# A change to a kernel

A Trainium2 kernel in raw Bass. Each change is traced through the code before it is run; then its result is given, and at the end why.

## The inputs

From the reference program:

~~~python
D_MODEL = 1024
BATCH = 1
SEQ = 256
DEPTH = 2
GRID_W = 64
CTX_LEN = 256
EPS = 1e-6
N_MOD = 9
DN_HEADS = 4
DN_HEAD_DIM = 128
DN_WIDTH = DN_HEADS * DN_HEAD_DIM
CONV_WIDTH = 3
DN_CHUNK = 64
DIFF_HEADS = 4
DIFF_QK_DIM = 64
DIFF_V_DIM = 2 * DIFF_QK_DIM
DIFF_WIDTH = DIFF_HEADS * DIFF_V_DIM
Q_BLOCK = 128
ROPE_BASE = 10000.0
RET_HEADS = 8
RET_KEY_DIM = D_MODEL // RET_HEADS
RET_VALUE_DIM = 2 * RET_KEY_DIM
RET_V_WIDTH = RET_HEADS * RET_VALUE_DIM
RET_CHUNK = 64
D_FF = 2816
N_AB_LAYERS = (DEPTH + 1) // 2
N_RET_LAYERS = DEPTH // 2
AB_SIZES = [DN_WIDTH] * 4 + [2 * DN_HEADS] * 2 + [DIFF_WIDTH] * 3
AB_IN = sum(AB_SIZES)
RET_SIZES = [RET_HEADS * RET_KEY_DIM] * 2 + [RET_V_WIDTH] * 2
RET_IN = sum(RET_SIZES)
kernel_name = "hybrid_deltanet_diffattn_retention_macaron_dit"
F32 = jnp.float32
~~~

The reference program's inputs, by name, type and shape:

~~~text
x: float32 [1, 256, 1024]
c: float32 [1, 1024]
ctx: float32 [1, 256, 1024]
c_ctx: float32 [1024]
ada_w: float32 [2, 1024, 9216]
ada_b: float32 [2, 9216]
norm_w: float32 [2, 3, 1024]
final_norm_w: float32 [1024]
ffn_w_in: float32 [2, 2, 1024, 5632]
ffn_w_out: float32 [2, 2, 2816, 1024]
ab_w_in: float32 [1, 1024, 3600]
ab_conv_w: float32 [1, 3, 1536]
dn_A_log: float32 [1, 2, 4]
dn_dt_bias: float32 [1, 2, 4]
dn_norm_w: float32 [1, 128]
diff_lambda: float32 [1, 4, 64]
diff_subln_w: float32 [1, 128]
ab_w_out: float32 [1, 1024, 1024]
ret_w_in: float32 [1, 1024, 6144]
ret_decay_logit: float32 [1, 2, 8]
ret_w_out: float32 [1, 2048, 1024]
~~~

## The kernel

This version passes the check below. Parts that the changes do not touch are left out, as marked.

~~~python
import math
import numpy as np
import concourse.bass as bass
from concourse import mybir
F32 = mybir.dt.float32
F32R = mybir.dt.float32r
BF16 = mybir.dt.bfloat16
ALU = mybir.AluOpType
ACT = mybir.ActivationFunctionType
AX = mybir.AxisListType
P = 128
D = 1024
KD = D // P
SEQ = 256
T = 2 * SEQ
NT = T // P
FF = 2816
NF = FF // P
FA, FB = 12, 10
DNH, DFH, RH = 4, 4, 8
EPS = 1e-6
LAMBDA_INIT = 0.8 - 0.6 * math.exp(0.0)
NADA = 2 * 9 * KD
CTX, LAT = slice(0, SEQ), slice(SEQ, T)
NEG = -1.0e30
LEVELS = 7
C_ID, C_ONE, C_TRIF, C_TRIB, C_CUTF, C_CUTB = range(6)
# ... lines 28 to 51 left out
    ahead = (np.arange(3 * P)[None, :] - P - np.arange(P)[:, None]).astype(f32)
# ... lines 53 to 60 left out
        self.sem, self.n, self.i, self.k = sem, 0, 0, 0
    def inc(self, instruction, by=1):
# ... lines 63 to 67 left out
        self.i, self.k, self.at = i, k, self.n
# ... lines 69 to 76 left out
def build(nc, a):
    sems = {}
    def sem(name):
        if name not in sems:
            sems[name] = nc.alloc_semaphore(name)
        return sems[name]
# ... lines 83 to 85 left out
    def put(name, shape, dt=F32, at=None):
        size = int(np.prod(shape[1:])) * (2 if dt == BF16 else 4)
        if at is None:
            at = cursor[0]
            cursor[0] += (size + 31) // 32 * 32
            assert cursor[0] <= end, (name, cursor[0], end)
        return nc.alloc_sbuf_tensor_at(name, shape, dt, offset=at), at
    x, _ = put("x", [P, KD, T])
    h_parts, at_h = put("h_parts", [P, 2, KD, T], F32R)
    h_lo, h_hi = h_parts[:, 0], h_parts[:, 1]
    first_squares, _ = put("first_squares", [P, KD, T], at=at_h)
    w_raw = [put(f"w_raw{i}", [P, 2048])[0] for i in range(2)]
    w_hi, w_lo = [None, None], [None, None]
    w_hi[0], at_ring = put("w_hi0", [P, 2048], F32R)
    w_lo[0], _ = put("w_lo0", [P, 2048], F32R)
    w_hi[1], _ = put("w_hi1", [P, 2048], F32R)
    w_lo[1], _ = put("w_lo1", [P, 2048], F32R)
    ada_w, at_ada = put("ada_w", [P, 2, D])
    silu_c, _ = put("silu_c", [P, 2, D])
    ada_product, _ = put("ada_product", [P, D], BF16)
    at_r = cursor[0]
    cursor[0] += 72 * 1024
    sil, at_sil = put("sil", [P, 2, T])
    prod, at_prod = put("prod", [P, 2, T])
# ... lines 110 to 116 stand in the diff
    vecs, _ = put("vecs", [P, 8])
    gate_in, _ = put("gate_in", [P, 2, 32])
    small, _ = put("small", [P, 512])
    hid_parts, _ = put("hid_parts", [P, 2, FA, T], F32R, at=at_r)
    hid_lo, hid_hi = hid_parts[:, 0], hid_parts[:, 1]
    ada00, _ = put("ada00", [P, KD, 2, D], at=at_r)
    w_hi.append(put("w_hi2", [P, 2048], F32R, at=at_r + 56 * 1024)[0])
    w_lo.append(put("w_lo2", [P, 2048], F32R, at=at_r + 48 * 1024)[0])
    idle_tile, _ = put("idle_tile", [P, T], BF16, at=at_r + 64 * 1024)
    one_column, _ = put("one_column", [P, 1], at=at_r + 65 * 1024)
    c_cols = small[:, 440:440 + 2 * KD]
    KB = 1024
    dn, _ = put("dn", [P, 4, DNH, T], at=at_r)
    df, _ = put("df", [P, 2 * DFH, T], at=at_r + 32 * KB)
    df_v, _ = put("df_v", [P, NT, DFH, P], at=at_r + 56 * KB)
    df_o, _ = put("df_o", [P, NT, DFH, P], at=at_r + 64 * KB)
    k_tok, _ = put("k_tok", [P, NT, DNH, P], at=at_r + 32 * KB)
    v_tok, _ = put("v_tok", [P, NT, DNH, P], at=at_r + 40 * KB)
    k_sq, _ = put("k_sq", [P, NT, DNH, P], at=at_r + 48 * KB)
    q_sq, _ = put("q_sq", [P, DNH, T], at=at_r + 16 * KB)
# ... lines 137 to 140 left out
        s0 = spots[10 * c:10 * c + 10]
# ... lines 142 to 155 left out
    levels, _ = put("levels", [P, LEVELS * P], at=at_ring + 28 * KB)
    g_rest, g_exps = (small[:, n:n + 64].rearrange("p (w n) -> p w n", w=2) for n in (160, 224))
    dn_o, _ = put("dn_o", [P, NT, DNH, P], at=at_r + 16 * KB)
    y_dn, _ = put("y_dn", [P, DNH, T], at=at_r)
    o_sq, _ = put("o_sq", [P, NT * DNH, P], at=at_r + 8 * KB)
    df_sq, _ = put("df_sq", [P, NT * DFH, P], at=at_r)
    y_df, _ = put("y_df", [P, DFH, T], at=at_h + 24 * KB)
    rq, _ = put("rq", [P, RH, SEQ], at=at_r)
    rk, _ = put("rk", [P, RH, T], at=at_r + 8 * KB)
    rv, _ = put("rv", [P, NT, 2 * D], at=at_r + 24 * KB)
    rg, _ = put("rg", [P, RH, 2, 256], at=at_r + 56 * KB)
    ry_span, _ = put("ry_span", [P, 4, 16, SEQ], F32R, at=at_r + 8 * KB)
    ry_parts = ry_span[:, 0:4:3]
    ry_lo, ry_hi = ry_span[:, 0], ry_span[:, 3]
    rc, _ = put("rc", [P, 8 * SEQ], at=at_ada)
    r_decay = [put(f"r_decay{i}", [P, 6 * P], at=(at_ada + 8 * KB, at_h)[i])[0] for i in range(2)]
# ... lines 172 to 177 stand in the diff
        return const[:, i * P:(i + 1) * P]
    ident, ones = c_(C_ID), c_(C_ONE)
    def over(ap, n):
        return ap.unsqueeze(1).to_broadcast([P, n, ap.shape[1]])
# ... lines 182 to 184 left out
    def run(name, n, elems, source):
        s0 = sum(r[2] for r in runs)
        runs.append((name, s0, n, elems, source))
    def ffn_runs(j):
        def up(f0):
            return lambda r: a["w_up"][j, bass.ds(f0 + r, 1)].rearrange("a p n -> (a p) n")
        def down(f0, nf):
            return lambda r: a["w_down"][j, bass.ds(r, 1), :, f0 * P:(f0 + nf) * P].rearrange("a p n -> (a p) n")
        run(f"up{j}a", FA, 2048, up(0))
        run(f"down{j}a", KD, FA * P, down(0, FA))
        run(f"up{j}b", FB, 2048, up(FA))
        run(f"down{j}b", KD, FB * P, down(FA, FB))
# ... lines 197 to 206 left out
    run("retg", 8, 2048, tiles("w_ret_t", 0))
    run("retq", 4, 2048, tiles("w_ret", 0))
# ... lines 209 to 221 stand in the diff
            with eng.Fori(0, looped) as i:
                for t, k in tallies:
                    t.enter(i, k)
                for b in range(2):
                    r = skip + 2 * i + b
                    body(s0 + r, (s0 + skip + b) % 2, r, ELEMS[s0 + skip + b])
                for t, k in tallies:
                    t.leave(looped)
            first = skip + 2 * looped
        else:
            first = skip
        for r in range(first, n):
            s = s0 + r
            body(s, s % 2, r, ELEMS[s + 2] if s + 2 < STEPS else 0)
    raw_ready = [sem(f"raw_ready{i}") for i in range(2)]
    hi_ready = sem("hi_ready")
    lo_ready = sem("lo_ready")
    step_done = sem("step_done")
    acc_free = sem("acc_free")
    silu_done = sem("silu_done")
    lat_copied, lat_product = sem("lat_copied"), sem("lat_product")
    hidden_hi = sem("hidden_hi")
    hidden_lo = sem("hidden_lo")
    sq_ready = sem("sq_ready")
    sq_added = sem("sq_added")
    ssq_done = sem("ssq_done")
    root_done = sem("root_done")
    inverse_done = sem("inverse_done")
    rstd_done = sem("rstd_done")
    mod_ready = sem("mod_ready")
    normed = sem("normed")
    shifted = sem("shifted")
    h_hi_done = sem("h_hi_done")
    h_lo_done = sem("h_lo_done")
    ada_ready = [sem(f"ada_ready{i}") for i in range(2)]
# ... lines 257 to 263 stand in the diff
    chunks_before = {n: KD * i for i, n in enumerate(whole)}
    seam_before = {n: i for i, n in enumerate(SEAMS)}
    squares_before, count = {"n00": 0}, 0
    for n in norms[1:]:
        squares_before[n] = count
        count += TAIL if n in SEAMS else KD
    seam_made, seam_placed, seam_squared = sem("seam_made"), sem("seam_placed"), sem("seam_squared")
    seam_summed, seam_rooted, seam_inverse, seam_spread = (sem(f"seam_{n}") for n in ("summed", "rooted", "inverse", "spread"))
# ... lines 272 to 274 left out
    def stream(cols):
        return 0 if cols == CTX else 1
    def token_tiles(cols):
# ... lines 278 to 287 stand in the diff
    const_loaded, mod_loaded, mod_biased = sem("const_loaded"), sem("mod_loaded"), sem("mod_biased")
    x_loaded = [sem(f"x_loaded{i}") for i in range(KD // 2)]
    ada00_ready = [sem(f"ada00_ready{k}") for k in range(KD)]
    idle_set, even_squared, odd_squared = sem("idle_set"), sem("even_squared"), sem("odd_squared")
    pair_summed = sem("pair_summed")
# ... lines 293 to 298 stand in the diff
        def scale_and_shift(k):
            sp.dma_start(first_weights(k), a["ada00"][k]).then_inc(ada00_ready[k], 16)
        sp.dma_start(c_cols, a["c_cols"]).then_inc(c_cols_loaded, 16)
        for i in range(KD // 2):
            sp.dma_start(x[:, 2 * i:2 * i + 2], a["xT"][:, 2 * i:2 * i + 2]).then_inc(x_loaded[i], 16)
        weights(0)
        scale_and_shift(0)
        sp.dma_start(silu_c[:, 0, :], a["c_ctx"].partition_broadcast(P)).then_inc(c_loaded, 16)
        sp.dma_start(silu_c[:, 1, :], a["c"][0, :].partition_broadcast(P)).then_inc(c_loaded, 16)
# ... lines 308 to 311 left out
        for name, s0, n, elems, source in runs:
            def load(s, slot, r):
                sp.wait_ge(lo_ready, s - 1)
                src = source(r)
                sp.dma_start(w_raw[slot][:, 0:elems], src).then_inc(raw_ready[slot], 16)
            first = 2 if s0 == 0 else 0
            m = (n - first) // 2
            if m >= 2:
                with sp.Fori(0, m) as i:
                    for b in range(2):
                        load(s0 + first + 2 * i + b, (s0 + first + b) % 2, first + 2 * i + b)
# ... lines 323 to 333 stand in the diff
            if wait:
                pool.wait_ge(ada_dot, 2 * t - 2)
# ... lines 336 to 339 left out
        for dst, key in ((conv_w[:], "conv_w"), (vecs[:, 0:1], "dn_norm"), (vecs[:, 1:2], "subln")):
            pool.dma_start(dst, a[key]).then_inc(loaded, 16)
        pool.dma_start(const[:, 2 * P:], a["const"][:, 2 * P:]).then_inc(loaded, 16)
        pool.dma_start(gate_in[:, 0, :], a["a_log"][0, :].partition_broadcast(P)).then_inc(loaded, 16)
        pool.dma_start(gate_in[:, 1, :], a["dt_bias"][0, :].partition_broadcast(P)).then_inc(loaded, 16)
        pool.dma_start(small[:, 0:16], a["ret_decay"][0, :].partition_broadcast(P)).then_inc(loaded, 16)
        pool.dma_start(small[:, 64:320], a["lam"][0, :].partition_broadcast(P)).then_inc(loaded, 16)
# ... lines 347 to 353 left out
        with pool.Fori(0, (NADA - ADA_BEFORE_DN) // 2) as i:
            for b in range(2):
# ... lines 356 to 371 stand in the diff
                act.activation(sil[:, slot, :].rearrange("p (u t) -> p u t", u=2), ps[:, 2 * slot:2 * slot + 2, CTX],
                               ACT.Copy).then_inc(lat_copied, 1)
            else:
                act.activation(sil[:, slot, 0:n], ps[:, 2 * slot, cols], ACT.Silu).then_inc(silu_done, 1)
            if ahead and not (isinstance(s, int) and s == 0):
                split_hi(act, s + 2, slot, ahead)
            act.wait_ge(acc_free, s + 3)
# ... lines 379 to 386 stand in the diff
            if ahead:
                split_hi(act, s + 2, slot, ahead)
        walk(act, name, body)
    def adds_before(norm):
        return 1 + sum(TAIL - 1 if n in SEAMS else KD - 2 for n in norms[1:norms.index(norm)])
# ... lines 392 to 400 left out
    warm_root, _ = put("warm_root", [P, 1])
    warmed = sem("warmed")
    SEAM = (NRM, NRM + 1)
    def act_down_norm(act, name, norm, cols):
        s0 = R[name][1]
        def body(s, slot, r, ahead):
            if norm in SEAMS and isinstance(r, int) and r >= TAIL:
                if r == TAIL:
                    act_seam(act, norm, s0 + TAIL)
                return
            if isinstance(r, int) and r == KD - 1:
                act.activation(warm_root[:], vecs[:, 2:3], ACT.Sqrt).then_inc(warmed, 1)
            if ahead:
                split_hi(act, s + 2, slot, ahead)
            act.wait_ge(acc_free, s + 3)
            act_square(act, norm, r, slot, cols)
        walk(act, name, body, skip=2)
# ... lines 418 to 428 left out
        def root(half):
            t = token_tiles(SEAMS[norm][half])
            act.wait_ge(seam_summed, done + half + 1)
            act.activation(norm_columns(norm, 0, 0)[:, t.start:t.stop], ps[:, SEAM[half], t.start:t.stop], ACT.Sqrt,
                           bias=vecs[:, 2:3], scale=1.0 / D).then_inc(seam_rooted, 1)
# ... lines 434 to 454 left out
    def act_seam_shift(act, norm, half, c):
        cols = SEAMS[norm][half]
        act.wait_ge(seam_scaled, seam_count(norm, half, KD) + c + 1)
        act.activation(h_hi[:, c, cols], scaled_part(c, cols), ACT.Identity,
                       bias=mod[:, norms.index(norm), 1, stream(cols), c:c + 1]).then_inc(seam_hi, 1)
# ... lines 460 to 466 stand in the diff
        def one(c, b):
            act.wait_ge(normed, base_c + c + 1)
            if norm == "n00":
                act.wait_ge(scale_made, c + 1)
                act.activation(mod[:, 0, 0, :, c], ps[:, 5 + c % 2, 0:2], ACT.Identity, bias=mod_tmp[:, 0, c:c + 1],
                               scale=norm_g[:, 0, c:c + 1])
                if c:
                    act.wait_ge(first_dot, 2 * c)
                act.activation(mod[:, 0, 1, :, c], mcol[:, :, c] if c else ps[:, 5, P:P + 2], ACT.Identity,
                               bias=mbias[:, c:c + 1]).then_inc(first_mod, 1)
# ... lines 477 to 479 left out
            for st, cols in live(norm):
                last = act.activation(sil[:, b, cols], prod[:, b, cols], ACT.Identity,
# ... lines 482 to 500 left out
            for b in range(2):
                one(2 * i + 2 + b, b)
# ... lines 503 to 509 stand in the diff
        act.dma_start(mbias[:], a["mbias"]).then_inc(mod_loaded, 16)
        act.dma_start(norm_g[:], a["norm_g"]).then_inc(mod_loaded, 16)
        act.wait_ge(sem("eps_set"), 1)
        act.activation(warm_root[:], vecs[:, 2:3], ACT.Sqrt).then_inc(warmed, 1)
        for r in range(0, KD, 2):
            act.wait_ge(x_loaded[r // 2], 16)
            act.activation(first_squares[:, r], x[:, r], ACT.Square).then_inc(even_squared, 1)
# ... lines 517 to 535 left out
        act_plain(act, "down2a")
        act_up(act, "up2b", ALL)
        act_down_norm(act, "down2b", "n11", ALL)
# ... lines 539 to 550 stand in the diff
        dve.tensor_tensor(w_lo[parts_of(s, slot)][:, 0:elems], w_raw[slot][:, 0:elems],
                          w_hi[parts_of(s, slot)][:, 0:elems].bitcast(F32), ALU.subtract).then_inc(lo_ready, 1)
    def ada_tile(dve, t, slot):
# ... lines 554 to 559 left out
    ada_next = [0]
    def dve_up(dve, name, cols, ada):
        u0, t0 = ups_before[name], ada_next[0]
# ... lines 563 to 569 stand in the diff
                    split_lo(dve, s + 2, slot, ahead)
                dve.wait_ge(silu_done, u0 + r + 1)
                dve.wait_ge(hidden_lo, u0 + r - 1)
                dve.tensor_tensor(prod[:, slot, 0:n], sil[:, slot, 0:n], sil[:, slot, n:2 * n], ALU.mult) \
                   .then_inc(lat_product, 1)
            else:
                dve.wait_ge(silu_done, u0 + r + 1)
                if not (isinstance(r, int) and u0 + r < 2):
                    dve.wait_ge(hidden_lo, u0 + r - 1)
                dve.tensor_tensor(prod[:, slot, 0:n], sil[:, slot, 0:n], ps[:, 2 * slot + 1, cols], ALU.mult) \
                   .then_inc(acc_free, 1)
# ... lines 581 to 592 stand in the diff
        total = streams[-1][1].stop - streams[0][1].start
        def body(s, slot, r, ahead):
            if norm and not (isinstance(r, int) and (r < 2 or norm in SEAMS and r > TAIL)):
                dve.wait_ge(sq_ready, squares_before[norm] + r)
                dve.wait_ge(sq_added, adds_before(norm) + r - 2)
                dve.tensor_tensor(sil[:, 0, 0:total], sil[:, 0, 0:total], prod[:, 1 - slot, 0:total], ALU.add) \
                   .then_inc(sq_added, 1)
            if not (norm in SEAMS and isinstance(r, int) and r >= TAIL):
                dve.wait_ge(step_done, s + 1)
# ... lines 602 to 606 left out
            for n, (st, cols) in enumerate(parts):
# ... lines 608 to 610 left out
                    order_v.wait_by(dve)
                last = dve.scalar_tensor_tensor(out=xc, in0=ps[:, 2 * slot, cols],
# ... lines 613 to 619 stand in the diff
        walk(dve, name, body, skip=2 if norm else 0, tallies=() if streams is BOTH else ((order_v, 2),))
        ada_next[0] += R[name][2] if ada else 0
# ... lines 622 to 639 left out
        def scale(half, c):
            dve_seam_scale(dve, norm, half, c, s6)
        def low(half, c):
            dve_seam_low(dve, norm, half, c)
# ... lines 644 to 678 left out
        cols = SEAMS[norm][half]
# ... lines 680 to 691 left out
        cols = SEAMS[norm][half]
# ... lines 693 to 697 left out
    def dve_mod(dve, norm):
        k = norms.index(norm)
        t = 3 * KD * k
        def bias(m):
            return over(mbias[:, t + m * KD:t + (m + 1) * KD], 2)
        dve.wait_ge(ada_dot, 2 * (t + 3 * KD))
        order_v.inc(dve.tensor_tensor(mod_tmp[:], mcol[:, :, t + KD:t + 2 * KD], bias(1), ALU.add))
        order_v.wait_by(dve)
        order_v.inc(dve.scalar_tensor_tensor(out=mod[:, k, 0], in0=mod_tmp[:], scalar=1.0,
                                             in1=over(norm_g[:, k, :], 2), op0=ALU.add, op1=ALU.mult))
        dve.tensor_tensor(mod[:, k, 1], mcol[:, :, t:t + KD], bias(0), ALU.add).then_inc(mod_ready, 1)
        order_v.wait_by(dve)
    def dve_gate(dve, norm):
        k = norms.index(norm)
        t = 3 * KD * k + 2 * KD
        dve.wait_ge(ada_dot, 2 * (t + KD))
        order_v.inc(dve.tensor_tensor(mod_tmp[:], mcol[:, :, t:t + KD], over(mbias[:, t:t + KD], 2), ALU.add))
        order_v.wait_by(dve)
        order_v.inc(dve.tensor_scalar(mod[:, k, 2], mod_tmp[:], 1.0 if k % 3 == 1 else 0.5, None, ALU.mult))
        order_v.wait_by(dve)
    def norm_columns(norm, t0, at):
        first = 320 + 16 * norms.index(norm) + at
        return small[:, first + t0:first + NT]
    def dve_inverse(dve, norm, t0):
        dve.wait_ge(root_done, whole.index(norm) + 1)
        dve.reciprocal(norm_columns(norm, t0, 8), norm_columns(norm, t0, 0)).then_inc(inverse_done, 1)
    def dve_modulate(dve, norm):
        base_c, cols = chunks_before[norm], streams_of(norm)
# ... lines 726 to 747 left out
    ONLY = ((1, LAT),)
    def vector_program(dve):
        dve.memset(vecs[:, 2:3], EPS).then_inc(sem("eps_set"), 1)
        dve.memset(vecs[:, 3:4], 0.0).then_inc(sq_added, 1)
        for slot in range(2):
# ... lines 753 to 778 left out
        def low(c):
            dve.wait_ge(h_hi_done, c + 1)
            dve.tensor_tensor(h_lo[:, c], sil[:, c % 2], h_hi[:, c].bitcast(F32), ALU.subtract).then_inc(h_lo_done, 1)
# ... lines 782 to 823 left out
        dve_up(dve, "up2b", ALL, 0)
        dve_mod(dve, "n11")
# ... lines 826 to 847 stand in the diff
            lo = w_lo[slot][:, off + k * P:off + (k + 1) * P]
            pe.matmul(out, lo, rhs_hi(k), start=first and k == 0, stop=False)
# ... lines 850 to 852 left out
    def pe_ready(pe, s):
        pe.wait_ge(lo_ready, s + 1)
        pe.wait_ge(acc_free, s + 1)
    def joint_products(pe, out, slot, off, parts, start, stop):
        pe.matmul(out, w_hi[slot][:, off:off + P], parts, start=start, stop=stop, skip_group_check=True)
        return pe.matmul(out[:, LAT], w_lo[slot][:, off:off + P], parts[:, 1], start=False, stop=stop,
                         skip_group_check=True)
    def pair_products(pe, s, slot, cols, norm=None, freed=None):
        pe.wait_ge(lo_ready, s + 1)
        pe.wait_ge(acc_free, s + 1 if freed is None else freed)
        for k in range(KD if norm else 0):
            pe.wait_ge(h_lo_done, chunks_before[norm] + k + 1)
            for u in range(2):
                if cols == LAT:
                    mm = joint_products(pe, ps[:, 2 * slot + u, :], slot, u * D + k * P, h_parts[:, :, k, LAT],
                                        k == 0, k == KD - 1)
                else:
                    mm = products(pe, ps[:, 2 * slot + u, cols], slot, u * D + k * P, 1, lambda _: h_hi[:, k, cols],
# ... lines 871 to 877 stand in the diff
                              lambda k: h_hi[:, k, cols], lambda k: h_lo[:, k, cols])
        mm.then_inc(step_done, 1)
    def pe_pairs(pe, name, cols, norm=None):
        def body(s, slot, r, ahead):
# ... lines 882 to 890 left out
        walk(pe, name, body, skip=4 if norm == "n00" else 2)
    def pe_ssq(pe, norm, r, squares, t0):
        for t in range(t0, NT):
            mm = pe.matmul(ps[:, NRM, t:t + 1], squares[:, (t - t0) * P:(t - t0 + 1) * P], ones[:, 0:1],
                           start=r == 0 and t == t0, stop=r == KD - 1, skip_group_check=True)
        return mm
    def pe_seam_sum(pe, norm, half, s6, part):
        cols, bank = SEAMS[norm][half], SEAM[half]
# ... lines 899 to 902 left out
        for n, squares in enumerate(operands):
# ... lines 904 to 909 left out
        cols, inverse = SEAMS[norm][half], norm_columns(norm, 0, 8)
# ... lines 911 to 916 left out
        s0 = R[name][1]
        for half, cols in enumerate(SEAMS[norm]):
# ... lines 919 to 933 left out
        for _ in range(n):
            pe.matmul(ps[:, 7, :], idle_tile[:, 0:P], idle_tile[:], start=True, stop=True)
    def unread(pe, out, n):
        for _ in range(n):
            pe.matmul(out, ident, ident, start=True, stop=True, skip_group_check=True)
# ... lines 939 to 946 left out
        def scale(n):
            pe.wait_ge(ada00_ready[n], 16)
            if n >= 2:
                pe.wait_ge(first_mod, n - 1)
            narrow(n, 0).then_inc(scale_made, 1)
# ... lines 952 to 985 left out
    def pe_down(pe, name, nk, parts, cols, norm=None, up=None, t0=0, ready=None, joined=0, begun=None):
        s0 = R[name][1]
        def half_chunk(i, half, between=lambda k: None):
# ... lines 989 to 1022 left out
        def body(s, slot, r, ahead):
# ... lines 1024 to 1038 left out
            for k in range(nk):
# ... lines 1040 to 1049 left out
                pe.matmul(ps[:, 2 * slot, cols], wlo, hi, start=k == 0, stop=False)
                pe.matmul(ps[:, 2 * slot, cols], whi, lo, start=False, stop=False)
# ... lines 1052 to 1064 stand in the diff
        for t in range(t0, NT):
            mm = pe.matmul(ps[:, NRM, t * P:(t + 1) * P], inverse[:, t:t + 1].to_broadcast([P, P]), ident,
                           start=True, stop=True)
        mm.then_inc(rstd_done, 1)
    def pe_ffn(pe, j, cols, of, norm, t0):
        for part, nf in (("a", FA), ("b", FB)):
            name = f"up{j}{part}"
            pe_pairs(pe, name, cols, norm=of if part == "a" else None)
            pe_down(pe, f"down{j}{part}", nf, lambda k: hid_parts[:, :, k, cols], cols,
                    norm=norm if part == "b" else None, up=ups_before[name] + nf, t0=t0)
    def tensor_program(pe):
# ... lines 1076 to 1097 left out
                ready=about_ready, joined=DFH)
        pe_ffn(pe, 1, ALL, "n02", "n10", 0)
        pe_ffn(pe, 2, ALL, "n10", "n11", 0)
# ... lines 1101 to 1111 stand in the diff
    ab_turned, ab_placed = sem("ab_turned"), sem("ab_placed")
    gates, _ = put("gates", [P, 12, 32])
    ab_tok, G_Y, G_ABS, G_EXP, G_S, G_S2, G_POLY, G_OUT = (gates[:, n, :] for n in range(8))
    log_decay, beta, g_tmp = gates[:, 8, :], gates[:, 9, :], gates[:, 10, :]
    ab_raw, _ = put("ab_raw", [P, NT, 16])
# ... lines 1117 to 1120 left out
    attn_s, _ = put("attn_s", [P, 6])
    attn_n, _ = put("attn_n", [P, 4, 8])
# ... lines 1123 to 1159 left out
    ATTN = [(h, qt, SEQ if qt < 2 else T) for h in range(DFH) for qt in range(NT)]
# ... lines 1161 to 1206 left out
        h, qt, nk = ATTN[n]
# ... lines 1208 to 1303 left out
    k_squared, k_summed, k_rooted = (sem(f"k_{n}") for n in ("squared", "summed", "rooted"))
# ... lines 1305 to 1328 left out
        act.activation(k_root, k_sum, ACT.Sqrt, bias=vecs[:, 2:3]).then_inc(k_rooted, 1)
# ... lines 1330 to 1403 left out
        raw, parts = (w[S_AB % 2][:, 0:D].rearrange("p (k n) -> p k n", k=KD) for w in (w_raw, w_hi))
# ... lines 1405 to 1429 left out
    df_squared, df_summed, df_rooted, df_scaled = (sem(f"df_{n}") for n in ("squared", "summed", "rooted", "scaled"))
# ... lines 1431 to 1872 left out
    o_squared, o_summed, o_rooted, o_scaled = (sem(f"dn_out_{n}") for n in ("squared", "summed", "rooted", "scaled"))
# ... lines 1874 to 2011 left out
    lg, _ = put("lg", [P, 32])
    rs, _ = put("rs", [P, 2, 6])
    r_exps, r_decayed = sem("ret_exps"), sem("ret_decayed")
    r_scores, r_weighed, r_mixed = sem("ret_scores"), sem("ret_weighed"), sem("ret_mixed")
    r_squared, r_rooted, r_inverse, r_scaled = (sem(f"ret_{n}") for n in ("squared", "rooted", "inverse", "scaled"))
# ... lines 2017 to 2021 left out
    def head_slots(eng, body, first=0):
# ... lines 2023 to 2026 left out
    S_RG, S_RV = R["retg"][1], R["retv"][1]
    COS_R, SIN_R = rc[:, 6 * SEQ:7 * SEQ], rc[:, 7 * SEQ:8 * SEQ]
    def windows(decay):
        return bass.AP(tensor=decay.tensor, offset=decay.offset, ap=[decay.ap[0], [P, 2], [1, SEQ]])
# ... lines 2031 to 2036 stand in the diff
        first = 2 * ((S_RV + t // 2) % 2)
        return first + t % 2 if r // 2 % 2 == 0 else 4 + t
# ... lines 2039 to 2044 left out
    S_RO = R["retout"][1]
    def retout_products(pe, i, first, last):
        slot = (S_RO + i) % 2
# ... lines 2048 to 2055 left out
        for part in ((0, 12, 14), (1, 0, 3), (0, 14, 16), (1, 3, 16)):
# ... lines 2057 to 2306 left out
def lay_out(x, c, ctx, c_ctx, ada_w, ada_b, norm_w, final_norm_w, ffn_w_in, ffn_w_out, ab_w_in, ab_conv_w,
# ... lines 2308 to 2322 left out
    return {
# ... lines 2324 to 2326 left out
        "ada00": np.stack([columns(ada_w[0, :, D:2 * D], KD),
                           np.concatenate([columns(ada_w[0, :, 0:D], KD)[:1],
# ... lines 2329 to 2337 stand in the diff
        "w_ret": pairs(ret_w_in[0][:, 0:2 * D], 16),
        "w_ret_t": np.concatenate([in_tokens(ret_w_in[0][:, 4 * D:6 * D]), in_tokens(ret_w_in[0][:, 2 * D:4 * D])]),
# ... lines 2340 to 2342 left out
        "a_log": np.tile(dn_A_log.reshape(1, 8), (1, NT)), "dt_bias": np.tile(dn_dt_bias.reshape(1, 8), (1, NT)),
# ... lines 2344 to 2346 left out
def kernel(**inputs):
    from concourse import bacc
    from concourse.bass_utils import run_bass_kernel_spmd
    arrays = {k: np.ascontiguousarray(v) for k, v in lay_out(**{k: np.asarray(v) for k, v in inputs.items()}).items()}
    nc = bacc.Bacc("TRN2", target_bir_lowering=False, num_devices=1)
# ... lines 2352 to 2359 stand in the diff
~~~

## The check

Each version is built for the chip and then run in the instruction-level simulator with its race detector on. The run must end, and the outputs must be finite and agree with the reference within bounds. A version can fail by a data race, a semaphore race, a deadlock, NaN or inf, wrong values, a read of memory that it has not written, or a refusal by the build. The simulator fills memory that was never written with NaN and refuses most reads of bytes that still belong to an earlier tile.

## Change 1, to the kernel above

~~~diff
--- before.py
+++ after.py
@@ -110,7 +110,7 @@
     const, _ = put("const", [P, NCONST])
     mcol, _ = put("mcol", [P, 2, NADA])
     mbias, _ = put("mbias", [P, NADA])
-    norm_g, _ = put("norm_g", [P, 7, KD])
+    norm_g, _ = put("norm_g", [P, 6, KD])
     mod, _ = put("mod", [P, 6, 3, 2, KD])
     mod_tmp, _ = put("mod_tmp", [P, 2, KD])
     conv_w, _ = put("conv_w", [P, 12, 3])
@@ -172,6 +172,14 @@
     r_back = [put(f"r_back{i}", [P, 6 * P], at=(at_ada + 11 * KB, at_h + 4 * KB)[i])[0] for i in range(2)]
     r_probs = [put(f"r_probs{i}", [P, 4 * SEQ], at=(at_sil, at_h + 20 * KB)[i])[0] for i in range(2)]
     r_square, _ = put("r_square", [P, 2 * SEQ], at=at_h + 28 * KB)
+    w_hi.append(put("w_hi3", [P, 2048], F32R, at=at_r + 24 * KB)[0])
+    w_lo.append(put("w_lo3", [P, 2048], F32R, at=at_r + 32 * KB)[0])
+    gate_row, _ = put("gate_row", [P, D], at=at_r + 40 * KB)
+    last_row, _ = put("last_row", [P, D], at=at_r + 44 * KB)
+    hid3_lo, _ = put("hid3_lo", [P, NF, SEQ], F32R, at=at_r)
+    hid3_hi, _ = put("hid3_hi", [P, NF, SEQ], F32R, at=at_r + 48 * KB)
+    y_rows, _ = put("y_rows", [P, 2, D], at=at_h)
+    y_square, _ = put("y_square", [P, 512], at=at_h + 8 * KB)
     ps = nc.alloc_psum_tensor("ps", [P, 8, 512], F32)
     NRM = 4
     def c_(i):
@@ -209,13 +217,14 @@
     run("retk", 4, 2048, tiles("w_ret", 4))
     run("retv", 8, 2048, tiles("w_ret_t", 8))
     run("retout", KD, 2048, tiles("w_ret_out", 0))
-    ffn_runs(3)
+    run("up3", NF, 2048, lambda r: a["w_up"][3, bass.ds(r, 1)].rearrange("a p n -> (a p) n"))
+    run("down3", NF // 2, 2048, lambda r: a["w_down3"][bass.ds(r, 1)].rearrange("a p n -> (a p) n"))
     R = {r[0]: r for r in runs}
     STEPS = sum(r[2] for r in runs)
     ELEMS = [r[3] for r in runs for _ in range(r[2])]
-    def walk(eng, name, body, tallies=(), skip=0, unrolled=False):
+    def walk(eng, name, body, tallies=(), skip=0, unrolled=False, left=2):
         _, s0, n, _, _ = R[name]
-        looped = 0 if unrolled else (n - 2 - skip) // 2
+        looped = 0 if unrolled else (n - left - skip) // 2
         for r in range(skip):
             body(s0 + r, (s0 + r) % 2, r, ELEMS[s0 + r + 2])
         if looped >= 2:
@@ -257,7 +266,7 @@
     ada_dot = sem("ada_dot")
     loaded = sem("loaded")
     c_silu = sem("c_silu")
-    norms = ["n00", "n01", "n02", "n10", "n11", "n12", "fin"]
+    norms = ["n00", "n01", "n02", "n10", "n11", "n12"]
     TAIL = KD - 2
     SEAMS = {"n01": (CTX, LAT), "n02": (CTX, LAT), "n10": (CTX, LAT), "n11": (LAT, CTX)}
     whole = [n for n in norms if n not in SEAMS]
@@ -278,10 +287,11 @@
         return range(cols.start // P, cols.stop // P)
     ups_before = {}
     count = 0
-    for j in range(4):
+    for j in range(3):
         for part, nf in (("a", FA), ("b", FB)):
             ups_before[f"up{j}{part}"] = count
             count += nf
+    ups_before["up3"] = count
     RESIDENT = 8
     ADA_START = 2 * KD
     c_cols_loaded, c_loaded = sem("c_cols_loaded"), sem("c_loaded")
@@ -293,6 +303,12 @@
     def first_weights(k):
         return ada00[:, KD - 1 - k]
     scale_made, first_dot, first_mod = sem("scale_made"), sem("first_dot"), sem("first_mod")
+    out_stored = sem("out_stored")
+    gate_spread, gate_row_ready = sem("last_gate_spread"), sem("gate_row_ready")
+    down_gated = sem("down_gated")
+    y_squared, y_floor, y_rooted, y_inverse, y_weighed, y_scaled, y_finished = (
+        sem(f"y_{n}") for n in ("squared", "floor", "rooted", "inverse", "weighed", "scaled", "finished"))
+    y_stat = [small[:, 320 + 8 * t:328 + 8 * t] for t in range(2)]
     def sp_program(sp):
         def weights(k):
             sp.dma_start(w_raw[k][:, 0:ELEMS[k]], runs[0][4](k)).then_inc(raw_ready[k], 16)
@@ -323,11 +339,12 @@
                 first += 2 * m
             for r in range(first, n):
                 load(s0 + r, (s0 + r) % 2, r)
-        for half in range(2):
-            chunks = slice(half * KD // 2, (half + 1) * KD // 2)
-            sp.wait_ge(sem("out_ready"), half + 1)
-            sp.dma_start(a["out"][:, chunks], x[:, chunks, LAT]).then_inc(sem("out_stored"), 16)
-        sp.wait_ge(sem("out_stored"), 32)
+        sp.wait_ge(y_scaled, 1)
+        sp.wait_ge(y_finished, 1)
+        sp.dma_start(a["out"][0], y_rows[:, 0]).then_inc(out_stored, 16)
+        sp.wait_ge(y_finished, 2)
+        sp.dma_start(a["out"][1, :, 512:D], y_rows[:, 1, 512:D]).then_inc(out_stored, 16)
+        sp.wait_ge(out_stored, 48)
     ADA_BEFORE_DN = ADA_START + 60 + 2
     def pool_program(pool):
         def tile(t, slot, wait=True):
@@ -356,16 +373,22 @@
                 tile(ADA_BEFORE_DN + 2 * i + b, b)
         pool_retention(pool)
     SEAM_FIRST = tuple(R[name][1] for name in ("diff", "up1a", "up2a", "retg"))
+    S_UP3, S_DOWN3 = R["up3"][1], R["down3"][1]
     def parts_of(s, slot):
+        if isinstance(s, int) and s == S_UP3 + 1:
+            return 3
         return 2 if isinstance(s, int) and s in (2,) + SEAM_FIRST else slot
     def split_hi(act, s, slot, elems):
-        act.wait_ge(raw_ready[slot], 8 * (s - slot) + 16)
+        if isinstance(s, int) and s >= S_DOWN3:
+            act.wait_ge(down_gated, s - S_DOWN3 + 1)
+        else:
+            act.wait_ge(raw_ready[slot], 8 * (s - slot) + 16)
         if not (isinstance(s, int) and s < 3):
-            act.wait_ge(step_done, s - 2 if isinstance(s, int) and s in SEAM_FIRST else s - 1)
+            act.wait_ge(step_done, s - 2 if isinstance(s, int) and s in SEAM_FIRST + (S_UP3 + 1,) else s - 1)
         act.activation(w_hi[parts_of(s, slot)][:, 0:elems], w_raw[slot][:, 0:elems], ACT.Copy).then_inc(hi_ready, 1)
     def act_up(act, name, cols):
         n = cols.stop - cols.start
-        u0 = ups_before[name] - ups_before["up3a"]
+        u0 = ups_before[name] - ups_before["up3"]
         def body(s, slot, r, ahead):
             act.wait_ge(step_done, s + 1)
             if cols == LAT:
@@ -379,8 +402,8 @@
             if cols == LAT:
                 act.activation(sil[:, slot, 0:n], sil[:, slot, 0:n], ACT.Silu).then_inc(silu_done, 1)
                 act.wait_ge(lat_product, u0 + r + 1)
-            act.activation(hid_hi[:, bass.ds(r, 1), cols].rearrange("p a n -> p (a n)"), prod[:, slot, 0:n],
-                           ACT.Copy).then_inc(hidden_hi, 1)
+            hidden = hid3_hi[:, bass.ds(r, 1), :] if cols == LAT else hid_hi[:, bass.ds(r, 1), cols]
+            act.activation(hidden.rearrange("p a n -> p (a n)"), prod[:, slot, 0:n], ACT.Copy).then_inc(hidden_hi, 1)
         walk(act, name, body, unrolled=cols == LAT, skip=2 if name == "up0a" else 0)
     def act_plain(act, name):
         def body(s, slot, r, ahead):
@@ -460,7 +483,7 @@
     def act_root(act, norm, t0, scale):
         k = norms.index(norm)
         act.wait_ge(ssq_done, sums_before(norm) + (KD // 2 if norm == "n00" else 1))
-        act.activation(norm_columns(norm, t0, 0), ps[:, NRM, t0:NT], ACT.Sqrt, bias=vecs[:, 2:3],
+        act.activation(norm_columns(norm, t0, 0), ps[:, LAST_NRM if norm == "n12" else NRM, t0:NT], ACT.Sqrt, bias=vecs[:, 2:3],
                        scale=scale).then_inc(root_done, 1)
     def act_modulate(act, norm):
         k, base_c = norms.index(norm), chunks_before[norm]
@@ -503,7 +526,7 @@
     def streams_of(norm):
         return slice(live(norm)[0][1].start, T)
     def live(norm):
-        return ((1, LAT),) if norm in ("n12", "fin") else ((0, CTX), (1, LAT))
+        return ((1, LAT),) if norm == "n12" else ((0, CTX), (1, LAT))
     ALL = slice(0, T)
     def scalar_program(act):
         act.dma_start(const[:, 0:2 * P], a["const"][:, 0:2 * P]).then_inc(const_loaded, 16)
@@ -539,12 +562,51 @@
         act_ret(act)
         act_down_norm(act, "retout", "n12", LAT)
         act_root(act, "n12", 2, 1.0 / D)
-        act_modulate(act, "n12")
-        act_up(act, "up3a", LAT)
-        act_plain(act, "down3a")
-        act_up(act, "up3b", LAT)
-        act_down_norm(act, "down3b", "fin", LAT)
-        act_root(act, "fin", 2, 1.0 / D)
+        act_last_entrance(act)
+        act_up(act, "up3", LAT)
+        act_last_down(act)
+    def last_scaled_part(c):
+        return (prod[:, 0, LAT], prod[:, 1, LAT], sil[:, 1, LAT], sil[:, 0, LAT])[c % 4]
+    def act_last_entrance(act):
+        for half in range(2):
+            act.wait_ge(gate_spread, half + 1)
+            act.activation(gate_row[:, half * 512:(half + 1) * 512], ps[:, 6 + half, :], ACT.Copy) \
+               .then_inc(gate_row_ready, 1)
+        for c in range(KD):
+            act.wait_ge(normed, chunks_before["n12"] + c + 1)
+            act.activation(h_hi[:, c, LAT], last_scaled_part(c), ACT.Identity, bias=mod[:, 5, 1, 1, c:c + 1]) \
+               .then_inc(h_hi_done, 1)
+    def act_last_down(act):
+        act.activation(warm_root[:], vecs[:, 2:3], ACT.Sqrt).then_inc(warmed, 1)
+        for r in range(NF // 2 - 2):
+            s = S_DOWN3 + r + 2
+            split_hi(act, s, s % 2, 2048)
+        def squares(t, half):
+            act.wait_ge(step_done, STEPS + 2 * t + half)
+            if 2 * t + half:
+                act.wait_ge(y_squared, 2 * t + half)
+            act.activation(y_square[:], ps[:, 4 + 2 * t + half, :], ACT.Square,
+                           accum_out=y_stat[t][:, half:half + 1]).then_inc(y_squared, 1)
+        def root(t):
+            act.wait_ge(y_floor, t + 1)
+            act.wait_ge(y_squared, 2 * t + 2)
+            act.activation(y_stat[t][:, 3:4], y_stat[t][:, 1:2], ACT.Sqrt, bias=y_stat[t][:, 2:3], scale=1.0 / D) \
+               .then_inc(y_rooted, 1)
+        def finish(t):
+            act.wait_ge(y_inverse, t + 1)
+            act.wait_ge(y_weighed, 2 * t + 1)
+            act.activation(y_rows[:, t, 0:512], y_rows[:, t, 0:512], ACT.Copy, scale=y_stat[t][:, 4:5]) \
+               .then_inc(y_scaled, 1)
+        squares(0, 0)
+        squares(0, 1)
+        root(0)
+        squares(1, 0)
+        finish(0)
+        squares(1, 1)
+        root(1)
+        finish(1)
+        act.wait_ge(y_scaled, 2)
+        act.dma_start(a["out"][1, :, 0:512], y_rows[:, 1, 0:512]).then_inc(out_stored, 16)
     order_v = Tally(sem("vector_order"))
     def split_lo(dve, s, slot, elems):
         dve.wait_ge(hi_ready, s + 1)
@@ -563,7 +625,7 @@
         n = cols.stop - cols.start
         def body(s, slot, r, ahead):
             if cols == LAT:
-                dve.wait_ge(lat_copied, u0 - ups_before["up3a"] + r + 1)
+                dve.wait_ge(lat_copied, u0 - ups_before["up3"] + r + 1)
                 parts = sil[:, slot, :].rearrange("p (u t) -> p u t", u=2)
                 dve.tensor_tensor(parts, ps[:, 2 * slot:2 * slot + 2, LAT], parts, ALU.add).then_inc(acc_free, 1)
                 if ahead:
@@ -581,12 +643,15 @@
                 if ahead and not (isinstance(s, int) and s == 0):
                     split_lo(dve, s + 2, slot, ahead)
             dve.wait_ge(hidden_hi, u0 + r + 1)
-            dve.tensor_tensor(hid_lo[:, bass.ds(r, 1), cols].rearrange("p a n -> p (a n)"), prod[:, slot, 0:n],
-                              hid_hi[:, bass.ds(r, 1), cols].rearrange("p a n -> p (a n)").bitcast(F32),
-                              ALU.subtract).then_inc(hidden_lo, 1)
+            low, high = (h[:, bass.ds(r, 1), :] if cols == LAT else g[:, bass.ds(r, 1), cols]
+                         for g, h in ((hid_lo, hid3_lo), (hid_hi, hid3_hi)))
+            dve.tensor_tensor(low.rearrange("p a n -> p (a n)"), prod[:, slot, 0:n],
+                              high.rearrange("p a n -> p (a n)").bitcast(F32), ALU.subtract).then_inc(hidden_lo, 1)
+            if cols == LAT and isinstance(r, int) and r >= NF - 3:
+                dve_gate_tile(dve, r - (NF - 3))
             for q in range(ada):
                 ada_tile(dve, t0 + ada * r + q, (t0 + q) % 2)
-        walk(dve, name, body, skip=2)
+        walk(dve, name, body, skip=2, left=4 if cols == LAT else 2)
         ada_next[0] += ada * R[name][2]
     def dve_down(dve, name, norm_gate, streams, ada, norm=None):
         k, t0 = norms.index(norm_gate), ada_next[0]
@@ -613,7 +678,7 @@
                                                 scalar=mod[:, k, 2, st, bass.ds(r, 1)], in1=xc,
                                                 op0=ALU.mult, op1=ALU.add)
             last.then_inc(acc_free, 1)
-            if ahead:
+            if ahead and not (isinstance(s, int) and s + 2 == S_UP3 + 1):
                 split_lo(dve, s + 2, slot, ahead)
             if ada:
                 ada_tile(dve, t0 + r, (t0 + slot + R[name][1]) % 2)
@@ -826,22 +891,76 @@
         dve_down(dve, "down2b", "n10", BOTH, 0, norm="n11")
         dve_ret(dve)
         dve_gate(dve, "n11")
+        dve_mod(dve, "n12")
+        dve_gate(dve, "n12")
         dve_down(dve, "retout", "n11", ONLY, 0, norm="n12")
-        dve_mod(dve, "n12")
+        dve_last_entrance(dve)
+        dve_up(dve, "up3", LAT, 0)
+        dve_last_down(dve)
+    def dve_gate_tile(dve, t):
+        s = S_DOWN3 + t
+        slot = s % 2
+        raw = w_raw[slot][:].rearrange("p (k n) -> p k n", k=2)
+        dve.wait_ge(raw_ready[slot], 8 * (s - slot) + 16)
+        dve.wait_ge(gate_row_ready, 2)
+        dve.tensor_tensor(raw, raw, over(gate_row[:], 2), ALU.mult).then_inc(down_gated, 1)
+    def dve_last_entrance(dve):
+        s, n = S_UP3 + 1, len(whole) - 1
+        slot = s % 2
+        dve.wait_ge(hi_ready, s + 1)
+        def low_half(half):
+            part = slice(half * 1024, (half + 1) * 1024)
+            return dve.tensor_tensor(w_lo[3][:, part], w_raw[slot][:, part], w_hi[3][:, part].bitcast(F32), ALU.subtract)
+        low_half(0)
         dve_inverse(dve, "n12", 2)
-        dve_modulate(dve, "n12")
-        dve_gate(dve, "n12")
-        dve_up(dve, "up3a", LAT, 0)
-        dve_down(dve, "down3a", "n12", ONLY, 0)
-        dve_up(dve, "up3b", LAT, 0)
-        dve_down(dve, "down3b", "n12", ONLY, 0, norm="fin")
-        dve_inverse(dve, "fin", 2)
-        dve.wait_ge(rstd_done, len(whole))
-        for c in range(KD):
-            last = dve.scalar_tensor_tensor(out=x[:, c, LAT], in0=x[:, c, LAT], scalar=norm_g[:, 6, c:c + 1],
-                                            in1=ps[:, NRM, LAT], op0=ALU.mult, op1=ALU.mult)
-            if c % (KD // 2) == KD // 2 - 1:
-                last.then_inc(sem("out_ready"), 1)
+        low_half(1).then_inc(lo_ready, 1)
+        dve.wait_ge(rstd_done, n + 1)
+        def scale(c):
+            if c >= 4:
+                dve.wait_ge(h_lo_done, chunks_before["n12"] + c - 3)
+            dve.scalar_tensor_tensor(out=last_scaled_part(c), in0=x[:, c, LAT], scalar=mod[:, 5, 0, 1, c:c + 1],
+                                     in1=ps[:, LAST_NRM, LAT], op0=ALU.mult, op1=ALU.mult).then_inc(normed, 1)
+        def low(c):
+            dve.wait_ge(h_hi_done, chunks_before["n12"] + c + 1)
+            dve.scalar_tensor_tensor(out=h_lo[:, c, LAT], in0=last_scaled_part(c), scalar=mod[:, 5, 1, 1, c:c + 1],
+                                     in1=h_hi[:, c, LAT].bitcast(F32), op0=ALU.add, op1=ALU.subtract) \
+               .then_inc(h_lo_done, 1)
+        scale(0)
+        scale(1)
+        for c in range(KD - 2):
+            low(c)
+            scale(c + 2)
+        low(KD - 2)
+        low(KD - 1)
+    def dve_last_down(dve):
+        for r in range(NF // 2 - 2):
+            s = S_DOWN3 + r + 2
+            split_lo(dve, s, s % 2, 2048)
+            if r + 3 < NF // 2:
+                dve_gate_tile(dve, r + 3)
+        dve.wait_ge(loaded, 16 * (RESIDENT + 1))
+        def weigh(t, half):
+            cols = slice(half * 512, (half + 1) * 512)
+            dve.wait_ge(step_done, STEPS + 2 * t + half)
+            return dve.tensor_tensor(y_rows[:, t, cols], ps[:, 4 + 2 * t + half, :], last_row[:, cols], ALU.mult)
+        def floor(t):
+            dve.wait_ge(y_squared, 2 * t + 1)
+            dve.tensor_scalar(y_stat[t][:, 2:3], y_stat[t][:, 0:1], 1.0 / D, EPS, ALU.mult, ALU.add).then_inc(y_floor, 1)
+        def finish(t):
+            dve.wait_ge(y_rooted, t + 1)
+            dve.reciprocal(y_stat[t][:, 4:5], y_stat[t][:, 3:4]).then_inc(y_inverse, 1)
+            dve.wait_ge(y_inverse, t + 1)
+            dve.wait_ge(y_weighed, 2 * t + 2)
+            dve.tensor_scalar(y_rows[:, t, 512:D], y_rows[:, t, 512:D], y_stat[t][:, 4:5], None, ALU.mult) \
+               .then_inc(y_finished, 1)
+        weigh(0, 0).then_inc(y_weighed, 1)
+        floor(0)
+        weigh(0, 1).then_inc(y_weighed, 1)
+        finish(0)
+        weigh(1, 0).then_inc(y_weighed, 1)
+        floor(1)
+        weigh(1, 1).then_inc(y_weighed, 1)
+        finish(1)
     def products(pe, out, slot, off, nk, rhs_hi, rhs_lo, first=True, last=True):
         for k in range(nk):
             hi = w_hi[slot][:, off + k * P:off + (k + 1) * P]
@@ -871,7 +990,7 @@
                                   lambda _: h_lo[:, k, cols], k == 0, k == KD - 1)
         for u in range(0 if norm else 2):
             for k in range(KD if cols == LAT else 0):
-                mm = joint_products(pe, ps[:, 2 * slot + u, :], slot, u * D + k * P, h_parts[:, :, k, LAT],
+                mm = joint_products(pe, ps[:, 2 * slot + u, :], parts_of(s, slot), u * D + k * P, h_parts[:, :, k, LAT],
                                     k == 0, k == KD - 1)
             if cols != LAT:
                 mm = products(pe, ps[:, 2 * slot + u, cols], parts_of(s, slot), u * D, KD,
@@ -1052,13 +1171,6 @@
                 mm = pe.matmul(ps[:, 2 * slot, cols], whi, hi, start=False, stop=k == nk - 1)
             mm.then_inc(step_done, 1)
         walk(pe, name, body, skip=2)
-        if norm and norm not in SEAMS:
-            pe.wait_ge(sq_added, adds_before(norm) + KD - 2)
-            pe_ssq(pe, norm, 0, sil[:, 0], t0)
-            if norm == "n12":
-                unread(pe, ps[:, 5, 0:P], 6)
-            pe.wait_ge(sq_ready, squares_before[norm] + KD)
-            pe_ssq(pe, norm, KD - 1, prod[:, (s0 + KD - 1) % 2], t0).then_inc(ssq_done, 1)
     def pe_rstd(pe, norm, t0):
         pe.wait_ge(inverse_done, whole.index(norm) + 1)
         inverse = norm_columns(norm, 0, 8)
@@ -1101,11 +1213,85 @@
         pe_ret(pe)
         pe_down(pe, "retout", 16, lambda k: ry_parts[:, :, k, :], LAT, norm="n12", t0=2,
                 begun=retout_two)
-        unread(pe, ps[:, 5, 0:P], 2)
-        pe_rstd(pe, "n12", 2)
-        unread(pe, ps[:, 5, 0:P], 10)
-        pe_ffn(pe, 3, LAT, "n12", "fin", 2)
-        pe_rstd(pe, "fin", 2)
+        pe_last_entrance(pe)
+        walk(pe, "up3", lambda s, slot, r, ahead: pair_products(pe, s, slot, LAT) if not (isinstance(r, int) and r == 0)
+             else pe_last_first(pe), skip=2)
+        pe_last_down(pe)
+    LAST_SLOT = S_UP3 % 2
+    LAST_NRM = 2 * (1 - LAST_SLOT) + 1
+    def pe_turn_rest(pe, n):
+        t, c = n // KD, n % KD
+        if c == 0 and t == 1:
+            pe.wait_ge(gate_row_ready, 2)
+        pe.matmul(ps[:, 4 + 2 * t + c // 4, (c % 4) * P:(c % 4 + 1) * P], x[:, c, SEQ + t * P:SEQ + (t + 1) * P], ident,
+                  start=c % 4 == 0, stop=False, skip_group_check=True)
+    def pe_gate_spread(pe, half):
+        for c in range(4):
+            mm = pe.matmul(ps[:, 6 + half, c * P:(c + 1) * P],
+                           mod[:, 5, 2, 1, 4 * half + c:4 * half + c + 1].to_broadcast([P, P]), ident,
+                           start=True, stop=True, skip_group_check=True)
+        mm.then_inc(gate_spread, 1)
+    def pe_last_entrance(pe):
+        def sums(first, squares):
+            for t in range(2, NT):
+                mm = pe.matmul(ps[:, LAST_NRM, t:t + 1], squares[:, (t - 2) * P:(t - 1) * P], ones[:, 0:1],
+                               start=first and t == 2, stop=not first, skip_group_check=True)
+            return mm
+        pe.wait_ge(sq_added, adds_before("n12") + KD - 2)
+        sums(True, sil[:, 0])
+        pe_gate_spread(pe, 0)
+        pe.wait_ge(sq_ready, squares_before["n12"] + KD)
+        sums(False, prod[:, (S_RO + KD - 1) % 2]).then_inc(ssq_done, 1)
+        pe.wait_ge(acc_free, S_UP3 + 2)
+        for n in range(2):
+            pe_turn_rest(pe, n)
+        inverse = norm_columns("n12", 0, 8)
+        pe.wait_ge(inverse_done, len(whole))
+        for t in range(2, NT):
+            mm = pe.matmul(ps[:, LAST_NRM, t * P:(t + 1) * P], inverse[:, t:t + 1].to_broadcast([P, P]), ident,
+                           start=True, stop=True)
+        mm.then_inc(rstd_done, 1)
+        pe_gate_spread(pe, 1)
+        for n in range(2, 4):
+            pe_turn_rest(pe, n)
+    def pe_last_first(pe):
+        slot = LAST_SLOT
+        pe_ready(pe, S_UP3)
+        for k in range(KD):
+            pe.wait_ge(h_lo_done, chunks_before["n12"] + k + 1)
+            for u in range(2):
+                mm = joint_products(pe, ps[:, 2 * slot + u, :], slot, u * D + k * P, h_parts[:, :, k, LAT],
+                                    k == 0, k == KD - 1)
+            if k < KD - 2:
+                for n in range(4 + 2 * k, 6 + 2 * k):
+                    pe_turn_rest(pe, n)
+        mm.then_inc(step_done, 1)
+    def pe_last_down(pe):
+        u0 = ups_before["up3"]
+        def block(t, j, qt, half, stop):
+            home, f = (S_DOWN3 + t) % 2, 2 * t + j
+            rows = slice(qt * P, (qt + 1) * P)
+            cols = slice(j * D + half * 512, j * D + (half + 1) * 512)
+            out = ps[:, 4 + 2 * qt + half, :]
+            pe.matmul(out, hid3_hi[:, f, rows], w_lo[home][:, cols], start=False, stop=False, skip_group_check=True)
+            pe.matmul(out, hid3_lo[:, f, rows], w_hi[home][:, cols], start=False, stop=False, skip_group_check=True)
+            return pe.matmul(out, hid3_hi[:, f, rows], w_hi[home][:, cols], start=False, stop=stop, skip_group_check=True)
+        for t in range(NF // 2 - 1):
+            pe.wait_ge(lo_ready, S_DOWN3 + t + 1)
+            for j in range(2):
+                pe.wait_ge(hidden_lo, u0 + 2 * t + j + 1)
+                for qt in range(2):
+                    for half in range(2):
+                        mm = block(t, j, qt, half, False)
+            mm.then_inc(step_done, 1)
+        t = NF // 2 - 1
+        pe.wait_ge(lo_ready, S_DOWN3 + t + 1)
+        pe.wait_ge(hidden_lo, u0 + NF)
+        for qt in range(2):
+            for half in range(2):
+                for j in range(2):
+                    mm = block(t, j, qt, half, j == 1)
+                mm.then_inc(step_done, 1)
     dnf = dn[:].rearrange("p a h t -> p (a h) t")
     S_AB = R["ab"][1]
     S_Z_END = R["about"][1]
@@ -2031,6 +2217,8 @@
     def pool_retention(pool):
         pool.wait_ge(ada_dot, 2 * NADA)
         pool.dma_start(rc[:], a["ret_tables"]).then_inc(tables_ready, 16)
+        pool.wait_ge(r_mixed, RH)
+        pool.dma_start(last_row[:], a["last_g"][0, :].partition_broadcast(P)).then_inc(loaded, 16)
     def gate_bank(r):
         return 2 * ((S_RG + r // 2) % 2)
     def value_bank(r, t):
@@ -2329,9 +2517,10 @@
                                            ada_w[0, :, 0:D].T.reshape(KD, P, D)[1:]])], axis=2),
         "c_cols": np.stack([c_ctx.reshape(KD, P), c.reshape(KD, P)], axis=-1).transpose(1, 0, 2).reshape(P, 2 * KD),
         "mbias": ada_b.reshape(NADA, P).T,
-        "norm_g": np.concatenate([norm_w.reshape(6, D), final_norm_w[None]]).reshape(7, KD, P).transpose(2, 0, 1),
+        "norm_g": norm_w.reshape(6, KD, P).transpose(2, 0, 1), "last_g": final_norm_w.reshape(1, D),
         "w_up": ffn_w_in.reshape(4, KD, P, 2, NF, P).transpose(0, 4, 2, 3, 1, 5).reshape(4, NF, P, 2 * D),
-        "w_down": ffn_w_out.reshape(4, NF, P, KD, P).transpose(0, 3, 2, 1, 4).reshape(4, KD, P, FF),
+        "w_down": ffn_w_out.reshape(4, NF, P, KD, P)[:3].transpose(0, 3, 2, 1, 4).reshape(3, KD, P, FF),
+        "w_down3": ffn_w_out.reshape(4, NF // 2, 2, P, D)[3].transpose(0, 2, 1, 3).reshape(NF // 2, P, 2 * D),
         "w_ab": np.concatenate([pairs(w_qk, 8), w_v, pairs(w[:, 0:2048], 16)]),
         "w_ab16": columns(np.pad(w[:, 2048:2064], ((0, 0), (0, P - 16)), mode="wrap"), 1)[0],
         "w_ab_out": columns(np.concatenate([ab_w_out[0][512:], ab_w_out[0][:512]]), KD),
@@ -2352,8 +2541,8 @@
     aps = {}
     for name, v in arrays.items():
         aps[name] = nc.dram_tensor(f"in_{name}", v.shape, mybir.dt.from_np(v.dtype), kind="ExternalInput").ap()
-    aps["out"] = nc.dram_tensor("out_y", (P, KD, SEQ), F32, kind="ExternalOutput").ap()
+    aps["out"] = nc.dram_tensor("out_y", (2, P, D), F32, kind="ExternalOutput").ap()
     build(nc, aps)
     r = run_bass_kernel_spmd(nc, [{f"in_{k}": v for k, v in arrays.items()}], core_ids=[0])
     got = r.results[0]["out_y"]
-    return got.transpose(2, 1, 0).reshape(1, SEQ, D)
+    return got.reshape(1, SEQ, D)
~~~

### Trace

1. Hunks in order.
- `norm_g` becomes 6 rows.
- New tiles over `at_r`: `w_hi3` 24–32 KB, `w_lo3` 32–40, `gate_row` 40–44, `last_row` 44–48, `hid3_lo` 0–22, `hid3_hi` 48–70. Over `at_h`: `y_rows` 0–8, `y_square` 8–10.
- Runs: one `up3` (22 steps) and `down3` (11 tiles); `walk` gains `left`. "fin" leaves `norms`; `ups_before` is rebuilt; new semaphores; `y_stat` in `small[320:336]`.
- SP stores and pool's `last_row` DMA.
- `parts_of`/`split_hi` get pair 3 and a `down_gated` wait.
- ACT, DVE and PE get a new entrance, `up3` and last down using banks 4–7 and `LAST_NRM`.
- Host arrays and output shape follow.

2. Do the new tiles fit and miss live data? The region is 72 KB and the highest end is 70 KB. `rv` covers 24–56, `ry_lo` 8–24, `ry_hi` 56–72. `w_hi[3]` lies on `rv`; its split waits `step_done` for S_UP3-1, so retout through r=6 has finished, long after PE used `rv`. `hid3` is first written after `step_done` S_UP3+1, when all retout reads of `ry` are over. `last_row` waits `r_mixed, RH`; the increment lines are left out, and the count of one per head cannot be checked here.

3. Is `loaded` right? Pool's earlier DMAs number 3 + 1 + 2 + 2 = 8 = `RESIDENT`. The ninth makes 144, and `dve.wait_ge(loaded, 16 * (RESIDENT + 1))` precedes every `weigh`. It closes.

4. Split of step S_UP3+1. ACT does it at retout r=7 (an int s, pair 3). DVE skips it there and does two halves in `dve_last_entrance` after `hi_ready` S_UP3+2; only the second half increments `lo_ready`. SP's load of S_UP3+3 needs `lo_ready` S_UP3+2, so raw is not overwritten early. PE's r=1 is in `skip=2`, so s is an int and `parts_of` gives 3. Step S_UP3+3 returns to the slot pair; its split waits for `step_done` S_UP3+2. Closed.

5. Norm sums. PE waits `adds_before("n12") + KD - 2`, which is six adds, r=2..7; the eighth square comes through `sq_ready`. The first matmul has start and clears the bank, t=3 overwrites clear bits, and the second pass adds. `LAST_NRM` is the odd bank of retout's last slot; the printed retout lines use `2 * slot`. `whole` is now n00 and n12, so `inverse_done` 2 and `rstd_done` 2 match two increments each. ACT's root reads the same `LAST_NRM`.

6. Is `mod[:, 5]` ready? `dve_mod` and `dve_gate` for n12 now precede retout on DVE. Their waits, `ada_dot` 288 = 2·144, match what pool's retention already required. PE reads the gate after `sq_added`, which later DVE instructions raise after `order_v.wait_by`. ACT reads the shift after `normed`, raised by a later instruction of the in-order DVE queue, with intervening semaphore waits. Closed.

7. Entrance buffers. `last_scaled_part` uses the LAT halves, 256–511; the square sums occupy 0–255. scale(4) reuses prod 0 after `h_lo_done` 9 (8 from n00, one here), raised by low(0), which itself waited for ACT's h_hi. scale(7) waits 12. Last: low(7) after h_hi_done 16. `up3` overwrites sil only after step_done S_UP3+1, which needs all eight lows.

8. Banks 4–7 during the entrance. Gate spread fills 6, then 7; ACT copies each after `gate_spread` 1 and 2. Turned x goes to bank 4 (n=0–3), 5 (n=4–7), 6 from n=8, which waits `gate_row_ready` 2. ACT copies both halves before its first h_hi, so no cycle: spread 1 needs only `inverse_done`. `acc_free` S_UP3+2 means step S_UP3-1 is freed (the count runs two ahead), so x is final. Each bank starts with start at c%4==0 and the other three overwrite clear bits, as the Trainium skill's PSUM page describes for matmuls without `first_mm`. Later down products add. PE r=1 overwrites `LAST_NRM` only after all lows.

9. Gated tiles. `dve_up` uses left=4: looped = (22-4-2)//2 = 8, r=2..17, then 18–21 as ints, so tiles 0, 1, 2 are gated at r=19, 20, 21. Tile 0's load needs split of r=20 (done at r=18). ACT's split of S_DOWN3 at r=20 waits `down_gated` 1, available. Tile 2's load needs `lo_ready` S_DOWN3+1, done at DVE r=20. In the last down, r=0 splits tile 2 and gates 3; r=7 gates 10; r=8 splits 10. ACT's split of S_DOWN3+2 waits `step_done` S_DOWN3+1, so tile 0 is consumed. No cycle.

10. Arithmetic of down. Host tile t, half j is f=2t+j, matching `f, rows` and `j * D + half * 512`. Gate factor for k=5 is 0.5 and multiplies the weight columns; residual x is already in the bank. Values agree.

11. Tail counts. Before the last tile `step_done` is STEPS-1; four increments give STEPS to STEPS+3, and squares/weigh wait STEPS+2t+half. floor waits `y_squared` 1 and 3, root 2 and 4, ACT finish `y_weighed` 1 and 3, DVE finish 2 and 4. ACT order 00, 01, root 0, 10, finish 0, 11, root 1, finish 1 and DVE's order satisfy each other. root computes s1/D + (s0/D + eps). `y_rows` overlays h_lo only after all `up3`. Stores: 16×3 = 48, and only the full sum is waited for. `y_stat` covers n00's spent columns.

12. Do ACT and DVE read one bank together? `squares(0, 0)` and `weigh(0, 0)` both wait for `step_done` STEPS and read bank 4, with nothing ordering them. The PSUM page says ScalarE-read with VectorE-read on one bank and quadrant raises a collision on the chip. Neither writes it, so the data is unchanged; the check named here is the simulator's race detector, and whether it flags two reads is not shown. This stays open.

13. Operands: DVE instructions take one PSUM input each; `last_g` and `w_down3` shapes match their DMAs; output [2, 128, 1024] reshapes to [1, 256, 1024].

14. Weighing: orders and counts all close except the read–read pair of step 12, which a detector of conflicting writes would leave alone. The riskiest new memory access is `w_hi[3]` over `rv`, closed by `step_done, s - 2` for S_UP3+1. The forecast is a pass, with a bank conflict as the chief alternative.

Verdict before the run: it passes the check (chance of passing: 66 in 100).

### Result

The version failed with a data race.

~~~text
PsumBankConflict: PSUM bank conflict (core 0): Activation READ(ps) and the earlier DVE READ(ps) both use PSUM bank 4, partitions 0-31, and nothing orders them: the earlier instruction is DVE instruction #1531 and engine Activation is only synchronized with DVE instructions through #1530.
Prior Instruction I-7047 : DVE TensorTensor wait:S[step_done]>=202 out=[dt.float32@y_rows_138_set:[[2048, 128], [1, 512]]] in=[dt.float32@ps_set+2048:[[4096, 128], [1, 512]], dt.float32@last_row_135_set:[[1024, 128], [1, 512]]] op=AluOpType.mult  update:S[y_weighed]++1
Current Instruction I-3120 : ACT Activation wait:S[step_done]>=202 out=[dt.float32@y_square_139_set:[[512, 128], [1, 512]], dt.float32@small_72_set+320:[[512, 128], [1, 1]]] in=[dt.float32@ps_set+2048:[[4096, 128], [1, 512]], 0, 1, 0] func=ActivationFunctionType.Square  update:S[y_squared]++1
~~~

## Trying a fix

Step 12 found this: ACT #I-3120, `squares(0, 0)`, and DVE I-7047, `weigh(0, 0)`, share bank 4 behind `step_done` 202. All four tail pairs match. `weigh(t, half)` must also wait for `y_squared` 2t+half+1; ACT waiting instead would delay the statistics that `floor` needs.

~~~diff
--- before.py
+++ after.py
@@ -943,4 +943,5 @@
             cols = slice(half * 512, (half + 1) * 512)
             dve.wait_ge(step_done, STEPS + 2 * t + half)
+            dve.wait_ge(y_squared, 2 * t + half + 1)
             return dve.tensor_tensor(y_rows[:, t, cols], ps[:, 4 + 2 * t + half, :], last_row[:, cols], ALU.mult)
         def floor(t):
~~~

Each bank from 4 to 7 is now read by ACT first and by DVE after the matching square. Every square precedes what it feeds: squares 1 and 2 need no DVE work, square 3 follows `root(0)`, and square 4 follows ACT `finish(0)`, whose DVE inputs are already issued. No cycle arises and no count changes. The remaining risk is a hidden fault in the stores or in the values. Chance of passing: 88 in 100.

The patched version passed the check.

The run confirms that one added DVE wait clears all four tail pairs; the patched version was not run on a chip. It cures the fault and gives up the overlap of each `weigh` with its own square, which is what may not overlap. The forecast's "already issued" is too strong: the reciprocal before ACT `finish(0)` still waits for `y_rooted`, though it stands ahead of `weigh(1, 0)` in the DVE queue. ACT's `root(0)` raises that semaphore before square 3 and needs only `floor(0)` and squares 1 and 2, so there is still no cycle.

## Why change 1 failed

The Trainium skill's PSUM page decides it: two engines may not be in one bank and quadrant at once, reads against reads included. Before the change, ACT's root and DVE's final multiply both read bank `NRM`, but `root_done`, `inverse_done` and `rstd_done` chained them. On a chip (not run) the outputs would be at risk: the page measured such reads raising `PSUM_COLLISION`, status 1004, mostly with wrong data.

The trace in hindsight. Step 12 found the exact pair and the exact rule, but did not count them as a fault. It said "Neither writes it, so the data is unchanged" and left the case open over what the race detector flags. The first claim does not follow: the PSUM page it cites says colliding readers mostly get wrong data. The second doubt is settled by the result, where two reads are reported as a bank conflict.

The step also stopped at bank 4, although `ps[:, 4 + 2 * t + half, :]` stands in both `squares` and `weigh`. Banks 5, 6 and 7 have the same gap: in the failing version `floor(0)`, `finish(0)` and `floor(1)` each order the next `weigh` only after an earlier square, not after its own.

Step 11 checked that the ACT and DVE counts satisfy each other, without asking which bank each wait protects. Step 14 then guessed that the detector minds only conflicting writes. The counts recomputed in steps 4, 5, 7, 9 and 11 hold.

To carry over. When a change lets ScalarE and VectorE both read a matmul result, find the semaphore that orders the two reads wherever they share a PSUM bank and a quadrant of 32 partitions. A shared wait on the matmul's `step_done` orders neither against the other, and two reads of one bank and quadrant already conflict.
